# A change to a kernel

A Trainium2 kernel in Tile. Each change is traced through the code before it is run; then its result is given, and at the end why.

## The inputs

From the reference program:

~~~python
D_MODEL = 2048
BATCH = 1
SEQ = 512
DEPTH = 1
CTX_LEN = 256
GRID_W = 64
HEAD_DIM = 128
D_GDN = 3 * D_MODEL // 8
D_HYENA = D_MODEL // 4
D_MLSTM = 3 * D_MODEL // 8
D_MIX = D_GDN + D_HYENA + D_MLSTM
GDN_HEADS = D_GDN // HEAD_DIM
MLSTM_HEADS = D_MLSTM // HEAD_DIM
GDN_CONV = 5
HYENA_ORDER = 2
HYENA_CONV = 3
FILTER_EMB = 33
FILTER_BANDS = (FILTER_EMB - 1) // 2
FILTER_HIDDEN = 64
DECAY_TARGET = 1e-2
FAST_DECAY_PCT = 0.3
SLOW_DECAY_PCT = 1.5
MIN_DECAY = math.log(DECAY_TARGET) / SLOW_DECAY_PCT
MAX_DECAY = math.log(DECAY_TARGET) / FAST_DECAY_PCT
CHUNK = 64
NORM_EPS = 1e-6
IN_SPLITS = (3 * D_GDN, D_GDN, 4 * GDN_HEADS, 3 * D_HYENA, D_HYENA, 3 * D_MLSTM, D_MLSTM, D_MLSTM, 4 * MLSTM_HEADS)
D_IN = sum(IN_SPLITS)
kernel_name = "hymba_gdn_hyena_mlstm_flow_block"
~~~

The reference program's inputs, by name, type and shape:

~~~text
x: float32 [1, 512, 2048]
c: float32 [1, 2048]
ctx: float32 [1, 256, 2048]
c_ctx: float32 [2048]
norm_w: float32 [1, 2048]
mod_w: float32 [1, 2048, 6144]
mod_b: float32 [1, 6144]
w_in: float32 [1, 2048, 9008]
gdn_conv: float32 [1, 5, 2304]
gdn_a_log: float32 [1, 2, 6]
gdn_dt_bias: float32 [1, 2, 6]
gdn_norm: float32 [1, 128]
hy_conv: float32 [1, 3, 1536]
hy_w1: float32 [1, 33, 64]
hy_b1: float32 [1, 64]
hy_freq: float32 [1, 64]
hy_w2: float32 [1, 64, 64]
hy_b2: float32 [1, 64]
hy_w3: float32 [1, 64, 2048]
hy_skip: float32 [1, 2, 512]
ml_gate_bias: float32 [1, 4, 6]
ml_norm: float32 [1, 128]
w_out: float32 [1, 2048, 2048]
final_norm: float32 [2048]
~~~

## The kernel

This version passes the check below. Parts that the changes do not touch are left out, as marked.

~~~python
import math
from contextlib import ExitStack
import numpy as np
import concourse.bass as bass
import concourse.tile as tile
from concourse import mybir
from concourse._compat import with_exitstack
F32 = mybir.dt.float32
F32R = mybir.dt.float32r
I32 = mybir.dt.int32
U8 = mybir.dt.uint8
AF = mybir.ActivationFunctionType
ALU = mybir.AluOpType
AX = mybir.AxisListType
D = 2048
KT = D // 128
SEQ = 512
CTX = 256
TOK = SEQ + CTX
NT = TOK // 128
NC_ = CTX // 128
NL = SEQ // 128
H = 6
NHY = 4
GRID = 64
EPS = 1e-6
BIG = 1.0e30
UNITS = 2 * NT
B3 = 4
RB = 2
GB = 4
R3 = 1
HP_OFF = 0
HP_PREP = 0
HP_SCAN = 0
HP_W = 0
LA = 0
L1 = 0.3
LINV = 36.0
LL = 2.0
LG = 8.0
LM = 0.5
LC = 6.0
LK = 2.5
LN = 14.0
WB = 5
Y0 = 3
B2 = 5
NF = 3
def _split(c):
    c = np.asarray(c, np.float64)
    f = np.ascontiguousarray(c.astype(np.float32))
    def rnd(a):
        b = np.ascontiguousarray(a.astype(np.float32)).view(np.uint32).astype(np.uint64)
        b = (b + 0x7FF + ((b >> 12) & 1)) & 0xFFFFF000
        return b.astype(np.uint32).view(np.float32).reshape(a.shape)
    hi = rnd(f)
    lo = rnd((c - hi.astype(np.float64)))
    return hi, lo
# ... lines 60 to 107 left out
GQ = 0
GZ = 2304
GAB = GZ + 768
HP = GAB + 24
HZ = HP + 1536
MQ = HZ + 512
MO = MQ + 2304
MZ = MO + 768
MG = MZ + 768
def _tiles():
    t = [HZ + 128 * NF]
    for h in range(H + 2):
        if h < H:
# ... lines 121 to 132 left out
NTILES = 67
def _pack(i):
# ... lines 135 to 154 left out
    o["wt"] = c(a).reshape(NTILES, 2, 128, 1024)
    o["wf"] = c(w[:, HZ:HZ + 128 * NF].reshape(KT, 128, 128 * NF))
    r6 = np.arange(6)
    gcols = np.concatenate([GAB + r6, GAB + 6 + r6, MG + 6 + r6, MG + 18 + r6,
# ... lines 159 to 172 left out
    o["w1"] = c(np.tile(g["hy_w1"][0], (1, 2)))
    o["b1"] = c(np.tile(np.stack([g["hy_b1"][0], g["hy_b2"][0], g["hy_freq"][0]], 1), (2, 1)))
    o["w2"] = c(np.tile(g["hy_w2"][0], (1, 2)))
# ... lines 176 to 183 left out
def block_kernel(ctx: ExitStack, tc: tile.TileContext, io, out, dbg=None):
    nc = tc.nc
    PE, ACT, DVE, POOL, SP = nc.tensor, nc.scalar, nc.vector, nc.gpsimd, nc.sync
    dbg = dbg or {}
    def dump(name, ap):
        if name in dbg:
            SP.dma_start(out=dbg[name], in_=ap)
    const = ctx.enter_context(tc.tile_pool(name="const", bufs=1))
    wp = ctx.enter_context(tc.tile_pool(name="wp", bufs=WB))
    pss = ExitStack()
    ps = pss.enter_context(tc.tile_pool(name="ps", bufs=1, space=bass.MemoryType.PSUM))
    dr = ctx.enter_context(tc.tile_pool(name="dr", bufs=1, space=bass.MemoryType.DRAM))
    def bank(tag, bufs, name=None):
        return ps.tile([128, 512], F32, tag=tag, bufs=bufs, name=name or tag)
    def p_ml():
        return bank("ml", 2)
    def p_mc():
        return bank("mc", 1)
    def p_acc():
        return bank("st", 3)
    def p_st():
        return bank("st", 3)
    def p_s():
        return bank("s", 2)
    def cload(name, shape, dt=F32, bc=False):
        t = const.tile(shape, dt, name="c_" + name)
        src = io[name]
        if bc:
            src = src.to_broadcast(shape)
        SP.dma_start(out=t, in_=src)
        return t
    cc = cload("cc", [128, 2 * KT])
    matv = io["mats"].rearrange("p (a b) -> p a b", a=4)
    ident = const.tile([128, 128], F32, name="ident")
    SP.dma_start(out=ident, in_=matv[:, 0])
    ones = const.tile([128, 128], F32, name="ones")
    POOL.memset(ones, 1.0)
    scol = const.tile([128, KT], F32, name="scol")
    def split_hi_lo(hi, lo, src, hi_src=None):
        ACT.activation(out=hi, in_=src, func=AF.Copy)
        DVE.tensor_tensor(out=lo, in0=src, in1=hi.bitcast(F32), op=ALU.subtract)
    def cond_cols(pool):
        th = pool.tile([128, 2 * KT], F32, name="th")
        hf = pool.tile([128, 2 * KT], F32, name="hf")
        DVE.tensor_single_scalar(out=hf, in_=cc, scalar=0.5, op=ALU.mult)
        ACT.activation(out=th, in_=hf, func=AF.Tanh)
        s = pool.tile([128, KT, 32], F32, name="s32")
        POOL.memset(s, 0.0)
        DVE.scalar_tensor_tensor(out=s[:, :, 0:2], in0=th.rearrange("p (k c) -> p k c", c=2), scalar=1.0,
                                 in1=hf.rearrange("p (k c) -> p k c", c=2), op0=ALU.add, op1=ALU.mult)
        return s
    def mod_block(b, pool, s32, tag, bufs):
        acc = p_st()
        for j in range(4):
            src = io["mw"][b, j]
            m = wp.tile([128, 1024], F32, tag="raw", bufs=RB, name="mw")
            SP.dma_start(out=m, in_=src[:, :1024])
            mm = [m[:, :512], m[:, 512:]]
            for g, tg in ((2, "whi"), (3, "wlo")):
                m = wp.tile([128, 512], F32, tag=tg, name="mw")
                SP.dma_start(out=m, in_=src[:, 512 * g:512 * g + 512])
                mm.append(m)
            for g in range(4):
                PE.matmul(acc[32 * g:32 * g + 32], s32[:, 4 * g + j, :], mm[g],
                          start=(j == 0), stop=(j == 3), tile_position=(0, 32 * g))
        mr = pool.tile([128, 512], F32, tag=tag, name="mr", bufs=bufs)
        ACT.activation(out=mr, in_=acc, func=AF.Copy)
        return mr
    def mm3(o, ah, al, bh, bl, start, stop):
        PE.matmul(o, ah, bh, start=start, stop=False)
        PE.matmul(o, ah, bl, start=False, stop=False)
        PE.matmul(o, al, bh, start=False, stop=stop)
    def rsqrt(pool, y, v, shape, tag, bufs):
        i = pool.tile(shape, I32, tag=tag, bufs=bufs, name="rs_i")
        DVE.tensor_single_scalar(out=i, in_=v.bitcast(I32), scalar=1, op=ALU.arith_shift_right)
        DVE.tensor_scalar(out=i, in0=i, scalar1=-1, scalar2=0x5F3759DF, op0=ALU.mult, op1=ALU.add)
        t = pool.tile(shape, F32, tag=tag, bufs=bufs, name="rs_t")
        src = i.bitcast(F32)
        for it in range(3):
            DVE.tensor_tensor(out=t, in0=src, in1=src, op=ALU.mult)
            DVE.tensor_tensor(out=t, in0=t, in1=v, op=ALU.mult)
            DVE.tensor_scalar(out=t, in0=t, scalar1=-0.5, scalar2=1.5, op0=ALU.mult, op1=ALU.add)
            DVE.tensor_tensor(out=y, in0=src, in1=t, op=ALU.mult)
            src = y
    wcount = [0]
    def w_pieces(src, n=1024, step=512, pool=None):
        raw = wp.tile([128, 1024], F32, tag="raw", bufs=RB, name="raw")
        SP.dma_start(out=raw[:, :n], in_=src)
        out_ = []
        for o in range(0, n, step):
# ... lines 274 to 277 left out
            hi = q.tile([128, 512], F32R, tag="whi", name="whi")
            lo = q.tile([128, 512], F32R, tag="wlo", name="wlo")
# ... lines 280 to 284 left out
    xp = xps.enter_context(tc.tile_pool(name="xp", bufs=1))
    cxs = ExitStack()
    cxp = cxs.enter_context(tc.tile_pool(name="cxp", bufs=1, side="right"))
    xh = xp.tile([128, KT, SEQ], F32R, name="xh")
    ch = cxp.tile([128, KT, CTX], F32R, name="ch")
    xl, cl = [None] * KT, [None] * KT
    def x_slot(lat, dt):
        if lat:
            return xp.tile([128, SEQ], dt, tag="xs", bufs=KT, name="xs")
        return cxp.tile([128, CTX], dt, tag="cs", bufs=KT, name="cs")
    hspec = dr.tile([2, 2, 4, 128, 512], F32, name="hspec")
    zd = dr.tile([KT, 128, SEQ], F32, name="zd")
    gt_d = dr.tile([1, D], F32, name="gt_d")
    yraw = dr.tile([KT, 128, SEQ], F32, name="yraw")
    rows_d = dr.tile([2 * H, 768], F32, name="rows_d")
    mrow_d = dr.tile([2 * H, SEQ], F32, name="mrow_d")
    ends_d = dr.tile([1, 2 * UNITS * H], F32, name="ends_d")
    with ExitStack() as st:
        sc0 = st.enter_context(tc.tile_pool(name="sc0", bufs=1, side="right"))
        sel = sc0.tile([128, 2], F32, name="sel")
        SP.dma_start(out=sel, in_=io["sel"])
        nw = sc0.tile([128, KT], F32, name="nw")
        SP.dma_start(out=nw, in_=io["nw"])
        mb = sc0.tile([128, 2, KT], F32, name="mb")
        SP.dma_start(out=mb, in_=io["mb"].rearrange("p (a k) -> p a k", a=2))
        shv = sc0.tile([128, KT, 2], F32, name="shv")
        scv = sc0.tile([128, KT, 2], F32, name="scv")
        s32 = cond_cols(sc0)
        DVE.tensor_copy(scol, s32[:, :, 0])
        sx0 = st.enter_context(tc.tile_pool(name="sx0", bufs=1, side="right"))
        sp0 = st.enter_context(tc.tile_pool(name="s0", bufs=1, side="right"))
        featsT = sp0.tile([33, SEQ], F32, tag="b2", bufs=B2, name="featsT")
        SP.dma_start(out=featsT, in_=io["featsT"])
        w1 = sp0.tile([33, 128], F32, name="w1")
        SP.dma_start(out=w1, in_=io["w1"])
        w2 = sp0.tile([64, 128], F32, name="w2")
        SP.dma_start(out=w2, in_=io["w2"])
        bf = sp0.tile([128, 3], F32, name="bf")
        SP.dma_start(out=bf, in_=io["b1"])
        alt = sp0.tile([128, 2], F32, name="alt")
        SP.dma_start(out=alt, in_=io["alt"])
        nde = sp0.tile([128, 4], F32, name="nde")
        SP.dma_start(out=nde, in_=io["ndelta"])
        tpos = sp0.tile([128, SEQ], F32, name="tpos")
# ... lines 329 to 338 left out
        for f in range(2):
            m = sp0.tile([128, 2, 4, 128], F32R, name=f"hc{f}")
            POOL.dma_start(out=m, in_=io["hc"][f].rearrange("p (a k c) -> p a k c", a=2, k=4).bitcast(F32R))
            hc.append(m)
        acc = sx0.tile([128, TOK], F32, name="acc")
        for k in range(KT):
            sq = sx0.tile([128, TOK], F32, tag="b3", bufs=4, name="sq") if k else acc
# ... lines 346 to 353 left out
        ms = sx0.tile([128, TOK], F32, tag="b3", bufs=4, name="ms")
# ... lines 355 to 357 left out
        def modulation(b):
            mr = mod_block(b, sc0, s32, "mr", 2)
            pt = p_s()
            for j in range(4):
                PE.matmul(pt[:, 2 * j:2 * j + 2], mr[:, 128 * j:128 * j + 128], sel, start=True, stop=True)
            ks = slice(2 * b, 2 * b + 2)
            for w, dst in ((0, shv), (1, scv)):
                DVE.tensor_tensor(out=dst[:, ks, :], in0=pt[:, 4 * w:4 * w + 4].rearrange("p (k c) -> p k c", c=2),
                                  in1=mb[:, w, ks].unsqueeze(2).to_broadcast([128, 2, 2]), op=ALU.add)
            DVE.scalar_tensor_tensor(out=scv[:, ks, :], in0=scv[:, ks, :], scalar=1.0,
                                     in1=nw[:, ks].unsqueeze(2).to_broadcast([128, 2, 2]),
                                     op0=ALU.add, op1=ALU.mult)
        def modulate(b):
            for k in range(2 * b, 2 * b + 2):
                u = sx0.tile([128, TOK], F32, tag="b3", bufs=4, name="xu")
                for o0, n, src, hi, lo, cond in ((0, SEQ, xr, xh, xl, 0), (SEQ, CTX, cr, ch, cl, 1)):
                    uu = u[:, o0:o0 + n]
                    DVE.scalar_tensor_tensor(out=uu, in0=src[k], scalar=scv[:, k, cond:cond + 1],
                                             in1=rb[:, o0:o0 + n], op0=ALU.mult, op1=ALU.mult)
                    ACT.activation(out=hi[:, k, :], in_=uu, func=AF.Identity, bias=shv[:, k, cond:cond + 1])
                    lo[k] = x_slot(cond == 0, F32R)
                    DVE.scalar_tensor_tensor(out=lo[k], in0=uu, scalar=shv[:, k, cond:cond + 1],
                                             in1=hi[:, k, :].bitcast(F32), op0=ALU.add, op1=ALU.subtract)
        pgl, pgc = p_ml(), p_mc()
        pz = [p_ml()] + [p_st() for _ in range(NF - 1)]
        def first_weights(b):
            graw = sc0.tile([128, 96], F32, tag="graw", bufs=2, name="graw")
            SP.dma_start(out=graw, in_=io["wg"][:, 96 * b:96 * b + 96])
            gw = sc0.tile([128, 2, 96], F32R, tag="gw", bufs=2, name="gw")
            split_hi_lo(gw[:, :, 0:48], gw[:, :, 48:96], graw.rearrange("p (k c) -> p k c", k=2))
            return gw, [w_pieces(io["wf"][2 * b + i], 128 * NF, 128 * NF)[0] for i in range(2)]
        def first_products(b, gw, ws):
            for i, (hi, lo) in enumerate(ws):
                k = 2 * b + i
                f, l = k == 0, k == KT - 1
                for o, xh_, xl_ in ((pgl, xh[:, k], xl[k]), (pgc[:, :CTX], ch[:, k], cl[k])):
                    if f:
                        PE.matmul(o[:96], gw[:, i], xh_, start=True, stop=False)
                    PE.matmul(o[:48], gw[:, i, 0:48], xl_, start=False, stop=False)
                    if not f:
                        PE.matmul(o[:96], gw[:, i], xh_, start=False, stop=l)
                for j in range(NF):
                    wh, wl = hi[:, 128 * j:128 * j + 128], lo[:, 128 * j:128 * j + 128]
                    PE.matmul(pz[j], wh, xh[:, k], start=f, stop=False)
                    PE.matmul(pz[j], wh, xl[k], start=False, stop=False)
                    PE.matmul(pz[j], wl, xh[:, k], start=False, stop=l)
        fws = {}
        for b in range(8):
            modulation(b)
            fws[b] = first_weights(b)
            if b:
                modulate(b - 1)
                first_products(b - 1, *fws[b - 1])
        modulate(7)
        first_products(7, *fws[7])
        for j in range(NF):
            th = sx0.tile([128, TOK], F32, tag="b3", bufs=4, name="zt0")[:, :SEQ]
# ... lines 415 to 418 left out
        def sin_layer(src_ps, bcol):
            v = sp0.tile([128, SEQ], F32, tag="b2", bufs=B2, name="sinv")
            DVE.tensor_scalar(out=v, in0=src_ps, scalar1=bf[:, bcol:bcol + 1], scalar2=bf[:, 2:3],
                              op0=ALU.add, op1=ALU.mult)
            n = sp0.tile([128, SEQ], F32, tag="b2", bufs=B2, name="sinn")
# ... lines 424 to 434 left out
            hT = sp0.tile([128, SEQ], F32, tag="b2", bufs=B2, name="sinh")
            ACT.activation(out=hT, in_=v, func=AF.Sin)
            return hT
        p = p_s()
        PE.matmul(p, w1, featsT, start=True, stop=True)
        h1 = sin_layer(p, 0)
        p = p_s()
        PE.matmul(p, w2, h1[:64], start=True, stop=True)
        h2 = sin_layer(p, 1)
        dump("h2", h2[:64])
        h2h = sp0.tile([128, SEQ], F32R, name="h2h")
        ACT.activation(out=h2h, in_=h2, func=AF.Copy)
        h2l = sp0.tile([64, SEQ], F32R, name="h2l")
        DVE.tensor_tensor(out=h2l, in0=h2[:64], in1=h2h[:64].bitcast(F32), op=ALU.subtract)
        for hb in range(2):
            for o in range(2):
                w3r = sp0.tile([128, 2, 256], F32, tag="w3r", bufs=1, name="w3r")
# ... lines 452 to 454 left out
                w3 = sp0.tile([128, 2, 256], F32R, tag="w3", bufs=2, name="w3")
                ACT.activation(out=w3, in_=w3r, func=AF.Copy)
                DVE.tensor_tensor(out=w3[64:], in0=w3r[64:], in1=w3[64:].bitcast(F32), op=ALU.subtract)
                ph = [[sp0.tile([128, 4, 256], F32R, tag=f"p{l}{s}", name="ph") for l in range(2)] for s in range(2)]
                for c in range(2):
                    j = 2 * hb + c
                    win = sp0.tile([128, SEQ], F32, tag="b2", bufs=B2, name="win")
                    ACT.activation(out=win, in_=tpos, func=AF.Exp, scale=nde[:, j:j + 1])
                    hw, rs = [], sp0.tile([128, 2], F32, tag="rs", bufs=2, name="rs")
                    for d in range(2):
                        pf = p_s()
                        cs = slice(128 * c, 128 * c + 128)
                        PE.matmul(pf, w3[:, d, cs], h2h, start=True, stop=False)
                        PE.matmul(pf, w3[:64, d, cs], h2l, start=False, stop=True)
                        hh = sp0.tile([128, SEQ], F32, tag="b2", bufs=B2, name="hw")
                        DVE.tensor_tensor(out=hh, in0=pf, in1=win, op=ALU.mult)
                        ab = sp0.tile([128, SEQ], F32, tag="b2", bufs=B2, name="habs")
# ... lines 472 to 476 left out
                    h0n = sp0.tile([128, SEQ], F32, tag="b2", bufs=B2, name="h0n")
                    DVE.tensor_single_scalar(out=h0n, in_=hw[0], scalar=rs[:, 0:1], op=ALU.mult)
                    hs = sp0.tile([128, 2, SEQ], F32, tag="hs", bufs=1, name="hs")
# ... lines 480 to 484 left out
                    for s in range(2):
                        pt = p_s()
                        for k in range(4):
                            PE.transpose(pt[:, 128 * k:128 * k + 128], hs[:, s, k // 2::2][:, 128 * (k % 2):128 * (k % 2) + 128], ident)
                        split_hi_lo(ph[s][0][:, :, 128 * c:128 * c + 128], ph[s][1][:, :, 128 * c:128 * c + 128],
                                    pt.rearrange("p (k c) -> p k c", k=4))
                for s in range(2):
                    for f in range(2):
                        m = hc[f]
                        pf = p_s()
                        for e in range(2):
                            for k in (2 * e, 2 * e + 1):
                                mm3(pf[:, 256 * e:256 * e + 256], m[:, 0, k], m[:, 1, k], ph[s][0][:, k],
                                    ph[s][1][:, k], k % 2 == 0, k % 2 == 1)
                        od = sp0.tile([128, 256], F32, tag="od", bufs=2, name="od")
                        ACT.activation(out=od, in_=pf[:, 256:], func=AF.Copy, scale=1.0 if s == 0 else alt[:, 0:1])
                        hv = sp0.tile([128, 2, 256], F32, tag="hv", bufs=2, name="hv")
# ... lines 502 to 534 left out
    def pieces_of(n, i):
        if n < NTILES and (n, i) not in ahead:
            ahead[n, i] = w_pieces(io["wt"][n, i])
        return ahead.get((n, i))
    def main_steps(with_ctx):
        n = tcount[0]
        tcount[0] += 1
        pieces = pieces_of(n, 0) + pieces_of(n, 1)
        pl = p_ml()
        pc = p_mc() if with_ctx else None
        for i, cost in enumerate(product(pieces, 128, pl, pc)):
            if i % 8 == LA:
                pieces_of(n + 1, i // 8)
            yield cost
        return pl, pc
    def run(steps):
        while True:
            try:
                next(steps)
            except StopIteration as e:
                return e.value
    def main_tile(with_ctx):
        return run(main_steps(with_ctx))
# ... lines 558 to 583 left out
    gp = gps.enter_context(tc.tile_pool(name="gp", bufs=1, reuse_waits="tile"))
    T72 = NT * 2 * H
    bet = gp.tile([128, NT, 12], F32, name="bet")
    ngc = gp.tile([128, NT, 12], F32, name="ngc")
    negc = gp.tile([128, NT, 12], F32, name="negc")
    egc = gp.tile([128, NT, 12], F32, name="egc")
    wint = gp.tile([128, NT, 12], F32, name="wint")
    kend = gp.tile([128, NT, 12], F32, name="kend")
    gend = gp.tile([128, NT, 12], F32, name="gend")
    am = gp.tile([128, NT, 12], F32, name="am")
    wend = gp.tile([128, NT, 12], F32, name="wend")
    emm = gp.tile([128, NT, 12], F32, name="emm")
    mdec = gp.tile([128, 2 * UNITS * H // 2], F32, name="mdec")
    with ExitStack() as st:
        g0 = st.enter_context(tc.tile_pool(name="g0", bufs=1, side="right", reuse_waits="tile"))
        triu = g0.tile([128, 128], F32, name="triu")
        SP.dma_start(out=triu, in_=matv[:, 1])
        tril = g0.tile([128, 128], F32, name="tril")
        SP.dma_start(out=tril, in_=matv[:, 2])
        gr = g0.tile([96, TOK], F32, name="gr")
        ACT.activation(out=gr[:, :CTX], in_=pgc[:96, :CTX], func=AF.Copy)
        ACT.activation(out=gr[:, CTX:], in_=pgl[:96], func=AF.Copy)
        bias = g0.tile([128, 48], F32, name="bias")
# ... lines 607 to 610 left out
        ealog = g0.tile([128, 12], F32, name="ealog")
        SP.dma_start(out=ealog, in_=io["alog"].to_broadcast([128, 12]))
        ACT.activation(out=ealog, in_=ealog, func=AF.Exp)
        ga = g0.tile([128, NT, 48], F32, name="ga")
        for t0, n in ((0, 4), (4, 2)):
            pt = p_s()
            for t in range(n):
                PE.transpose(pt[:, 96 * t:96 * t + 96], gr[:, 128 * (t0 + t):128 * (t0 + t) + 128], ident[:96, :96])
            pv = pt[:, :96 * n].rearrange("p (t c) -> p t c", t=n)
            DVE.tensor_tensor(out=ga[:, t0:t0 + n], in0=pv[:, :, 0:48], in1=bias.unsqueeze(1).to_broadcast([128, n, 48]),
                              op=ALU.add)
            DVE.tensor_tensor(out=ga[:, t0:t0 + n], in0=ga[:, t0:t0 + n], in1=pv[:, :, 48:96], op=ALU.add)
        u = g0.tile([128, NT, 24], F32, name="u24")
        DVE.tensor_copy(u[:, :, 0:12], ga[:, :, 0:12])
        DVE.tensor_single_scalar(out=u[:, :, 12:24], in_=ga[:, :, 12:24], scalar=-1.0, op=ALU.mult)
        e = g0.tile([128, NT, 24], F32, name="e24")
        DVE.scalar_tensor_tensor(out=e, in0=u, scalar=-1.0, in1=u, op0=ALU.mult, op1=ALU.min)
        ACT.activation(out=e, in_=e, func=AF.Exp)
        d2 = g0.tile([128, NT, 24], F32, name="d24")
# ... lines 630 to 632 left out
        z = g0.tile([128, NT, 24], F32, name="z24")
        DVE.tensor_tensor(out=z, in0=e, in1=e, op=ALU.mult)
        pw = g0.tile([128, NT, 24], F32, name="p24")
# ... lines 636 to 642 left out
        gl = g0.tile([128, NT, 24], F32, name="gl")
# ... lines 644 to 650 left out
        DVE.reciprocal(out=bet, in_=bet)
        pcs = p_s()
        pcv = pcs[:, :NT * 24].rearrange("p (t c) -> p t c", t=NT)
        for d, tri in ((0, triu), (1, tril)):
# ... lines 655 to 658 left out
        cs = g0.tile([128, NT, 24], F32, name="cs")
        DVE.tensor_copy(cs, pcv)
        pts = p_s()
        ptv = pts[:, :NT * 12].rearrange("p (t c) -> p t c", t=NT)
        PE.matmul(ptv, ones, gl[:, :, 0:12], start=True, stop=True)
# ... lines 664 to 672 left out
        mut = g0.tile([128, NT, 12], F32, name="mut")
        pmt = p_s()
        muend = g0.tile([H, 2, 2, NT], F32, name="muend")
        for d in range(2):
            grow = g0.tile([H, TOK], F32, name="grow", bufs=2)
            arow = g0.tile([H, TOK], F32, name="arow", bufs=2)
            brow = g0.tile([H, TOK], F32, name="brow", bufs=2)
            for src, dst in ((gc, grow), (am, arow), (bc, brow)):
                for t0, n in ((0, 4), (4, 2)):
                    pr = p_st()
                    for t in range(n):
                        PE.transpose(pr[:H, 128 * t:128 * t + 128], src[:, t0 + t, 6 * d:6 * d + 6], ident)
                    ACT.activation(out=dst[:, 128 * t0:128 * (t0 + n)], in_=pr[:H, :128 * n], func=AF.Copy)
            POOL.dma_start(out=rows_d[6 * d:6 * d + 6, :], in_=grow)
            mu = g0.tile([H, TOK], F32, name="mu", bufs=2)
            zr = g0.tile([H, 128], F32, name="zr")
# ... lines 689 to 707 left out
            mr2 = g0.tile([H, SEQ], F32, name="mr2", bufs=2)
# ... lines 709 to 713 left out
        eb = g0.tile([128, 2, H, 2, NT], F32, name="eb")
# ... lines 715 to 744 left out
    s1 = s1s.enter_context(tc.tile_pool(name="s1", bufs=1, side="right", reuse_waits="tile"))
    gcw = gp.tile([128, 18, 5], F32, name="gcw")
    SP.dma_start(out=gcw, in_=io["gconv"].rearrange("p (a b) -> p a b", a=18))
    DVE.tensor_single_scalar(out=gcw, in_=gcw, scalar=0.5, op=ALU.mult)
    mask = gp.tile([128, UNITS, 32], U8, name="mask")
    mk = s1.tile([128, 32], F32, tag="junk", bufs=1, name="mk")
    SP.dma_start(out=mk, in_=io["mask"])
    DVE.tensor_copy(mask, mk.unsqueeze(1).to_broadcast([128, UNITS, 32]))
    Uu = gp.tile([128, UNITS, 32], F32, name="Uu")
    POOL.memset(Uu, 0.0)
    def evac(pl, pc):
        raw = s1.tile([128, TOK], F32, tag="raw3", bufs=R3, name="raw3")
        if pc is not None:
            ACT.activation(out=raw[:, :CTX], in_=pc[:, :CTX], func=AF.Copy)
        ACT.activation(out=raw[:, CTX:], in_=pl, func=AF.Copy)
        return raw
# ... lines 761 to 777 left out
    def gdn_in(n, nm, with_ctx):
        pl, pc = yield from main_steps(with_ctx)
        raw = evac(pl, pc)
        a0 = 0 if with_ctx else CTX
        o = s1.tile([128, TOK - a0], F32, tag=nm, bufs=1 if nm == "vT" else 2, name=nm)
        conv(o, raw, gcw[:, n], with_ctx)
        ACT.activation(out=raw[:, a0:], in_=o, func=AF.Tanh)
        DVE.scalar_tensor_tensor(out=o, in0=raw[:, a0:], scalar=1.0, in1=o, op0=ALU.add, op1=ALU.mult)
        return o
    G64 = s1.tile([128, NT, 64], F32, name="G64")
    POOL.memset(G64, 0.0)
    QS = [slice(32 * q, 32 * q + 32) for q in range(4)]
    def invert(MF):
        Mc = s1.tile([128, UNITS, 32], F32, tag="Mc", name="Mc")
# ... lines 792 to 794 left out
        Mb = s1.tile([128, NT, 32], F32, tag="Y", name="Mb")
        DVE.transpose(out=Mb.rearrange("p u c -> p (u c)"), in_=Mc[:, NT:].rearrange("p u c -> p (u c)"))
        mblk = dr.tile([2, NT, 128, 32], F32, tag="mblk", bufs=2, name="mblk")
        ublk = dr.tile([2, 2, NT, 4, 16, 16], F32, tag="ublk", bufs=2, name="ublk")
        ACT.dma_start(out=mblk[0].rearrange("c p i -> p c i"), in_=Mc[:, 0:NT])
        ACT.dma_start(out=mblk[1].rearrange("c p i -> p c i"), in_=Mb)
        W = s1.tile([96, 16, 16], F32, tag="W16", name="W16")
# ... lines 802 to 805 left out
        U = s1.tile([96, 16, 16], F32, tag="U16", name="U16")
# ... lines 807 to 809 left out
        X = s1.tile([96, 64], F32, tag="X16", name="X16")
        T = s1.tile([96, 512], F32, tag="yo", bufs=1, name="T16")
        def blk(t, s, r0, c0, dims, off=0):
            o = (r0 * 16 + c0) * s + off
            w = t.rearrange("p r c -> p (r c)")[:, o:o + 1]
            st_ = {"a": [2 * s * 17, 8 // s], "r": [16, s], "c": [1, s], "0": [0, s]}
            return bass.AP(tensor=w.tensor, offset=w.offset, ap=[list(w.ap[0])] + [st_[x] for x in dims])
# ... lines 817 to 849 left out
        def tr():
            t = s1.tile([128, UNITS, 32], F32, tag="Ul", bufs=1, name="Ul")
            DVE.transpose(out=t.rearrange("p u c -> p (u c)"), in_=Uu.rearrange("p u c -> p (u c)"))
            return t
        Ul = tr()
        yield 0, LINV
        py = p_s()
        pv = py[:, :UNITS * 32].rearrange("p (u c) -> p u c", c=32)
        for u in range(UNITS):
# ... lines 859 to 863 left out
        Y = s1.tile([128, UNITS, 32], F32, tag="Y", name="Y")
        ACT.activation(out=Y, in_=pv, func=AF.Copy)
        pz = p_s()
        pv = pz[:, :UNITS * 32].rearrange("p (u c) -> p u c", c=32)
        for u in range(UNITS):
# ... lines 869 to 872 left out
        U32 = s1.tile([128, UNITS, 32], F32, tag="Mc", name="U32")
        POOL.tensor_copy(U32, Uu)
        DVE.copy_predicated(out=U32, mask=mask, data=pv)
        L32 = s1.tile([128, UNITS, 32], F32, tag="Ul", bufs=1, name="L32")
        DVE.transpose(out=L32.rearrange("p u c -> p (u c)"), in_=U32.rearrange("p u c -> p (u c)"))
        fw, bw = slice(0, NT), slice(NT, UNITS)
        def Uc(Q, u):
            return U32[Q, u] if u < NT else L32[Q, u]
        def Lc(Q, u):
            return L32[Q, u] if u < NT else U32[Q, u]
        for q, Q in enumerate(QS):
            C = slice(32 * (q % 2), 32 * (q % 2) + 32)
# ... lines 885 to 887 left out
        yield 0, 3 * LL
        py = p_s()
        pv = py[:, :NT * 32].rearrange("p (u c) -> p u c", c=32)
        for c in range(NT):
# ... lines 892 to 896 left out
        Y = s1.tile([128, NT, 32], F32, tag="Y", name="Y")
        ACT.activation(out=Y, in_=pv, func=AF.Copy)
        yield 0.8, LL
        pv0, pv1 = (p_s()[:, :NT * 32].rearrange("p (u c) -> p u c", c=32) for _ in range(2))
        for c in range(NT):
            for e in (0, 2):
# ... lines 903 to 909 left out
        for q, Q in enumerate(QS):
            r = q ^ 1
            R = QS[r]
# ... lines 913 to 920 left out
        A, B = slice(0, 64), slice(64, 128)
        py = p_s()
        pv = py[:, :NT * 64].rearrange("p (u c) -> p u c", c=64)
        for c in range(NT):
            for u, a, b, pa, pb in ((c, A, B, 0, 64), (NT + c, B, A, 64, 0)):
                PE.matmul(pv[b, c], MF[u // NT][a, c, b], G64[a, c], start=True, stop=True, tile_position=(pa, pb))
        Y = s1.tile([128, NT, 64], F32, tag="Y", name="Y")
        ACT.activation(out=Y, in_=pv, func=AF.Copy)
        yield 1.0, LL
        pz = p_s()
        pv = pz[:, :NT * 64].rearrange("p (u c) -> p u c", c=64)
        for c in range(NT):
# ... lines 933 to 937 left out
    def head_norm(o_sb, eps_ap, eps_imm, ss, kt_out, bank):
        v = s1.tile([128, NL], F32, tag="hn_v", bufs=2, name="hn_v")
# ... lines 940 to 943 left out
        r = s1.tile([128, NL], F32, tag="hn_r", bufs=2, name="hn_r")
# ... lines 945 to 947 left out
        yield 0, LN
        pt = bank()
        for t in range(NL):
            PE.transpose(pt[:, 128 * t:128 * t + 128], o_sb[:, t], ident)
        yo = s1.tile([128, SEQ], F32, tag="yo", bufs=1, name="yo")
        ACT.activation(out=yo, in_=pt, func=AF.Copy)
        POOL.dma_start(out=yraw[kt_out], in_=yo)
        yield 0.6, 0.0
    def gdn_prep(h, kT, vT, qT):
        G = {}
        for i in range(3):
            for d in range(2):
                g = s1.tile([128, 2, 128], F32, tag="G", bufs=GB, name="G")
# ... lines 961 to 966 left out
        kt = s1.tile([128, NT, 128], F32, tag="kt", bufs=2, name="kt")
        vr = s1.tile([128, NT, 128], F32, tag="vr", bufs=2, name="vr")
        ssk = s1.tile([128, NT], F32, tag="ssk", bufs=2, name="ssk")
        junk = s1.tile([128, 128], F32, tag="junk", bufs=1, name="junk")
        for t0, n in ((0, 4), (4, 2)):
            pt = p_s()
            for t in range(n):
                PE.transpose(pt[:, 128 * t:128 * t + 128], kT[:, 128 * (t0 + t):128 * (t0 + t) + 128], ident)
            DVE.tensor_copy(kt[:, t0:t0 + n], pt[:, :128 * n].rearrange("p (t c) -> p t c", c=128))
            for t in range(t0, t0 + n):
                ACT.activation(out=junk[:, :128], in_=kt[:, t], func=AF.Square, accum_out=ssk[:, t:t + 1])
            yield 0.15 * n, 0.0
        DVE.tensor_single_scalar(out=ssk, in_=ssk, scalar=EPS, op=ALU.add)
        rk = s1.tile([128, NT], F32, tag="rk", bufs=2, name="rk")
        rsqrt(s1, rk, ssk, [128, NT], "rsq", 4)
        nk = s1.tile([128, NT], F32, tag="nk", bufs=2, name="nk")
        DVE.tensor_tensor(out=nk, in0=ssk, in1=rk, op=ALU.mult)
        DVE.tensor_tensor(out=rk, in0=rk, in1=rk, op=ALU.mult)
        dd = s1.tile([128, 2, NT], F32, tag="dd", bufs=2, name="dd")
        DVE.tensor_tensor(out=dd, in0=bet.rearrange("p t (d h) -> p d t h", d=2)[:, :, :, h],
                          in1=rk.unsqueeze(1).to_broadcast([128, 2, NT]), op=ALU.mult)
        nd = s1.tile([128, 2, NT], F32, tag="nd", bufs=2, name="nd")
        DVE.tensor_single_scalar(out=nd, in_=dd, scalar=-1.0, op=ALU.mult)
        qsq = s1.tile([128, SEQ], F32, tag="yo", bufs=1, name="qsq")
        ACT.activation(out=qsq, in_=qT, func=AF.Square)
        yield 0, 2.0
        pq = p_s()
        for t in range(NL):
            PE.matmul(pq[:, t:t + 1], qsq[:, 128 * t:128 * t + 128], ones[:, 0:1], start=True, stop=True)
        eq = s1.tile([128, NL], F32, tag="eq", bufs=2, name="eq")
        DVE.tensor_scalar(out=eq, in0=pq[:, :NL], scalar1=EPS, scalar2=128.0 * EPS, op0=ALU.add, op1=ALU.mult)
        yield 0.3, LK
        MF = [s1.tile([128, NT, 128], F32, tag="big3", bufs=B3, name="M") for _ in range(2)]
        AT = s1.tile([128, 2, NL, 128], F32, tag="AT", bufs=2, name="AT")
        for t in range(NT):
            pk = p_s()
            kc = kT[:, 128 * t:128 * t + 128]
            PE.matmul(pk[:, 0:128], kc, kc, start=True, stop=True)
            if t >= NC_:
                PE.matmul(pk[:, 128:256], kc, qT[:, 128 * (t - NC_):128 * (t - NC_) + 128], start=True, stop=True)
            for d in range(2):
                ex = s1.tile([128, 128], F32, tag="ex", bufs=2, name="ex")
# ... lines 1009 to 1017 left out
        for t0, n in ((0, 4), (4, 2)):
            pt = p_s()
            for t in range(n):
                PE.transpose(pt[:, 128 * t:128 * t + 128], vT[:, 128 * (t0 + t):128 * (t0 + t) + 128], ident)
            for t in range(n):
                ACT.activation(out=vr[:, t0 + t], in_=pt[:, 128 * t:128 * t + 128], func=AF.Copy,
                               scale=nk[:, t0 + t:t0 + t + 1])
            yield 0.15 * n, 0.0
# ... lines 1026 to 1029 left out
    def gdn_scan(h, kT, qT, kt, vr, dd, eq, AT, MF):
        S = [None, None]
        o_sb = s1.tile([128, NL, 128], F32, tag="osb", bufs=1, name="osb")
        ss = s1.tile([128, NL], F32, tag="ss", bufs=2, name="ss")
        junk = s1.tile([128, 128], F32, tag="junk", bufs=1, name="junk")
        for n in range(NT):
            ts_ = [n, (1, 0, 5, 4, 3, 2)[n]]
            pp = [p_st() for _ in range(2)]
            r = [vr[:, t] for t in ts_]
            uu, s = [None, None], [None, None]
            for d, t in enumerate(ts_):
                if S[d] is not None:
                    PE.matmul(pp[d][:, 0:128], kT[:, 128 * t:128 * t + 128], S[d], start=True, stop=True)
                    r[d] = s1.tile([128, 128], F32, tag="r", bufs=2, name="r")
# ... lines 1044 to 1046 left out
            for d, t in enumerate(ts_):
                PE.matmul(pp[d][:, 128:256], MF[d][:, t], r[d], start=True, stop=True)
                uu[d] = s1.tile([128, 128], F32, tag=f"u{d}", bufs=2, name="u")
                DVE.tensor_single_scalar(out=uu[d], in_=pp[d][:, 128:256], scalar=dd[:, d, t:t + 1], op=ALU.mult)
                yield 0.22, L1
            for d, t in enumerate(ts_):
                if n + 1 < NT:
                    ke = s1.tile([128, 128], F32, tag="ke", bufs=2, name="ke")
# ... lines 1055 to 1057 left out
                    s[d] = s1.tile([128, 128], F32, tag=f"S{d}", bufs=2, name="S")
# ... lines 1059 to 1080 left out
            S = s
        if h == 0:
            dump("o_gdn", o_sb.rearrange("p t c -> p (t c)"))
        yield from head_norm(o_sb, eq, None, ss, h, p_st)
    def z_tile(k):
        pl, _ = yield from main_steps(False)
        th = s1.tile([128, SEQ], F32, tag="zt", bufs=2, name="zt")
        ACT.activation(out=th, in_=pl, func=AF.Tanh, scale=0.5)
        DVE.scalar_tensor_tensor(out=th, in0=th, scalar=1.0, in1=pl, op0=ALU.add, op1=ALU.mult)
        POOL.dma_start(out=zd[k], in_=th)
    heads = H if "one" not in dbg else 1
    came, prepared, scanned = {}, {}, set()
    def gdn_head(h):
        kT = yield from gdn_in(3 * h, "kT", True)
        qT = yield from gdn_in(3 * h + 1, "qT", False)
        vT = yield from gdn_in(3 * h + 2, "vT", True)
        if h == 0:
            dump("kT", kT)
            dump("qT", qT)
        came[h] = (kT, vT, qT), clock[0] + LC
    def preps():
        for h in range(heads):
            yield lambda: h in came and clock[0] >= came[h][1] and (h < 2 or h - 2 in scanned)
            prepared[h] = yield from gdn_prep(h, *came[h][0])
    def scans():
        for h in range(heads):
            yield lambda: h in prepared
            yield from gdn_scan(h, *prepared[h])
            scanned.add(h)
    def gdn_tiles():
        yield from z_tile(6 + NF)
        for h in range(heads + 2):
            if h < heads:
                yield from gdn_head(h)
            if 0 < h <= heads:
                yield from z_tile(h - 1)
                yield from z_tile(9 + h)
# ... lines 1118 to 1129 left out
    def ml_in(nm, with_ctx, func, scale):
        pl, pc = yield from main_steps(with_ctx)
        a0 = 0 if with_ctx else CTX
        o = s1.tile([128, TOK - a0], F32, tag=nm, bufs=1 if nm == "vT" else 2, name=nm)
        if with_ctx:
            ACT.activation(out=o[:, :CTX], in_=pc[:, :CTX], func=func, scale=scale)
        ACT.activation(out=o[:, CTX - a0:], in_=pl, func=func, scale=scale)
        return o
    def ml_scan(h, kT, vT, qT, oT):
        rows = []
        for d in range(2):
            g = s1.tile([128, NL, 128], F32, tag="big3", bufs=B3, name="mrow")
# ... lines 1142 to 1144 left out
        kt = s1.tile([128, NT, 128], F32, tag="kt", bufs=2, name="kt")
        v1 = s1.tile([128, NT, 129], F32, tag="vr", bufs=2, name="v1")
        POOL.memset(v1[:, :, 128:129], 1.0)
        for src, dst in ((kT, kt), (vT, v1)):
            for t0, n in ((0, 4), (4, 2)):
                pt = p_s()
                for t in range(n):
                    PE.transpose(pt[:, 128 * t:128 * t + 128], src[:, 128 * (t0 + t):128 * (t0 + t) + 128], ident)
                ACT.activation(out=dst[:, t0:t0 + n, 0:128], in_=pt[:, :128 * n].rearrange("p (t c) -> p t c", c=128),
                               func=AF.Copy)
                yield 0.15 * n, 0.0
# ... lines 1156 to 1159 left out
        PT = s1.tile([128, 2, NL, 128], F32, tag="AT", bufs=2, name="PT")
        for j in range(NL):
            t = j + NC_
            pk = p_s()
            PE.matmul(pk[:, 0:128], kT[:, 128 * t:128 * t + 128], qT[:, 128 * j:128 * j + 128], start=True, stop=True)
            for d in range(2):
                ex = s1.tile([128, 128], F32, tag="ex", bufs=2, name="ex")
# ... lines 1167 to 1169 left out
        o_sb = s1.tile([128, NL, 128], F32, tag="osb", bufs=1, name="osb")
        Cn = [None, None]
        for n in range(NT):
            for d in range(2):
                t = n if d == 0 else (1, 0, 5, 4, 3, 2)[n]
                col = 6 * d + h
                pp = p_st()
                last = n + 1 == NT
                if not last:
                    ke = s1.tile([128, 128], F32, tag="ke", bufs=2, name="ke")
# ... lines 1180 to 1187 left out
                if not last:
                    s = s1.tile([128, 129], F32, tag=f"S{d}", bufs=2, name="Cn")
# ... lines 1190 to 1195 left out
                if t >= NC_:
                    nm = s1.tile([128, 129], F32, tag="r", bufs=2, name="nm")
# ... lines 1198 to 1200 left out
                    dn = s1.tile([128, 1], F32, tag="dn", bufs=2, name="dn")
# ... lines 1202 to 1210 left out
                yield (0.22 if t < NC_ else 0.44 if last else 0.66), LM
        pt = p_s()
        for j in range(NL):
            PE.transpose(pt[:, 128 * j:128 * j + 128], oT[:, 128 * j:128 * j + 128], ident)
        if h == 0:
            dump("h_ml", o_sb.rearrange("p t c -> p (t c)"))
        DVE.scalar_tensor_tensor(out=o_sb.rearrange("p t c -> p (t c)"), in0=pt, scalar=1.0,
                                 in1=o_sb.rearrange("p t c -> p (t c)"), op0=ALU.add, op1=ALU.mult)
        ss = s1.tile([128, NL], F32, tag="ss", bufs=2, name="ss")
        junk = s1.tile([128, 128], F32, tag="junk", bufs=1, name="junk")
        for j in range(NL):
            ACT.activation(out=junk, in_=o_sb[:, j], func=AF.Square, accum_out=ss[:, j:j + 1])
        yield from head_norm(o_sb, None, 4.0 * EPS, ss, 10 + h, p_s)
    def residual_gate():
        for b in range(4):
            acc = s1.tile([128, 512], F32, tag="raw3", bufs=R3, name="gacc")
            for j in range(8):
                m = wp.tile([128, 1024], F32, tag="raw", bufs=RB, name="mg")
# ... lines 1229 to 1236 left out
                if j < 7:
                    yield 0, LG
            pg = p_s()
            PE.matmul(pg[0:1], ones[:, 0:1], acc, start=True, stop=True)
            m = wp.tile([128, 1024], F32, tag="raw", bufs=RB, name="mbt")
# ... lines 1242 to 1246 left out
    def ml_tiles():
        for h in range(heads):
            kT = yield from ml_in("kT", True, AF.Copy, float(np.float32(128.0 ** -0.5)))
            qT = yield from ml_in("qT", False, AF.Copy, 1.0)
            vT = yield from ml_in("vT", True, AF.Copy, 1.0)
            oT = yield from ml_in("zt", False, AF.Tanh, 0.5)
            mcame[h] = (kT, vT, qT, oT), clock[0] + 1.0
    def ml_scans():
        for h in range(heads):
            yield lambda: h in mcame and clock[0] >= mcame[h][1]
            yield from ml_scan(h, *mcame[h][0])
    def gates_row():
        yield lambda: 0 in mcame
        yield from residual_gate()
    def fill():
        yield from gdn_fill
        yield from ml_tiles()
# ... lines 1264 to 1272 left out
    yp0 = ctx.enter_context(tc.tile_pool(name="yp0", bufs=1, side="right", reuse_waits="tile"))
    s2s = ExitStack()
    s2 = s2s.enter_context(tc.tile_pool(name="s2", bufs=1, side="right", reuse_waits="tile"))
    hcw = s2.tile([128, 12, 3], F32, name="hcw")
    SP.dma_start(out=hcw, in_=io["hconv"].rearrange("p (a b) -> p a b", a=12))
    skip = s2.tile([128, 2, 4], F32, name="skip")
    SP.dma_start(out=skip, in_=io["skip"].rearrange("p (a b) -> p a b", a=2))
    iv = []
    for f in range(4):
        t = s2.tile([128, 2, 2, 256], F32R, name=f"iv{f}")
        POOL.dma_start(out=t, in_=io["iv"][f].rearrange("p (a b t) -> p a b t", a=2, b=2).bitcast(F32R))
        iv.append(t)
    yv = s2.tile([128, NHY, SEQ], F32, name="yv")
    def hy_in(n, dst):
        pl, _ = main_tile(False)
        raw = s2.tile([128, TOK], F32, tag="hraw", bufs=1, name="hraw")
        ACT.activation(out=raw[:, CTX:], in_=pl, func=AF.Copy)
        w = hcw[:, n]
        DVE.tensor_single_scalar(out=dst, in_=raw[:, CTX:], scalar=w[:, 1:2], op=ALU.mult)
        ry = dst.rearrange("p (r c) -> p r c", c=GRID)
        rr = raw[:, CTX:].rearrange("p (r c) -> p r c", c=GRID)
        for j, o in ((0, -1), (2, 1)):
            l, r = max(0, -o), max(0, o)
            DVE.scalar_tensor_tensor(out=ry[:, :, l:GRID - r], in0=rr[:, :, l + o:GRID - r + o],
                                     scalar=w[:, j:j + 1], in1=ry[:, :, l:GRID - r], op0=ALU.mult, op1=ALU.add)
    def fold(ap):
        return ap[:, :, 256:512][:, :, ::-1]
    def long_conv(o, gates):
        for hb in range(2):
            y2 = yv[:, 2 * hb:2 * hb + 2]
            eo = s2.tile([128, 2, 2, 256], F32, tag="eo", name="eo")
# ... lines 1304 to 1306 left out
            for s in range(2):
                pt = p_s()
                for k in range(2):
                    for c in range(2):
                        PE.transpose(pt[:, 256 * k + 128 * c:256 * k + 128 * c + 128],
                                     eo[:, s, c, 128 * k:128 * k + 128], ident)
                hi = s2.tile([128, 2, 256], F32R, tag=f"eh{s}", name="eh")
                lo = s2.tile([128, 2, 256], F32R, tag=f"el{s}", name="el")
                split_hi_lo(hi, lo, pt.rearrange("p (k c) -> p k c", k=2))
                sp.append((hi, lo))
            O = [[s2.tile([128, 4, 256], F32R, tag=f"O{a}{b}", name="O") for b in range(2)] for a in range(2)]
            for f in range(4):
                m = s2.tile([128, 2, 2, 2, 128], F32R, tag="fw", bufs=2, name="fw")
                POOL.dma_start(out=m, in_=io["fw"][f].rearrange("p (a b k c) -> p a b k c", a=2, b=2, k=2).bitcast(F32R))
                hs = s2.tile([128, 2, 256], F32, tag="hs", bufs=2, name="hs")
# ... lines 1322 to 1324 left out
                for a in range(2):
                    p = p_s()
                    for k in range(2):
                        mm3(p[:, :256], m[:, a, 0, k], m[:, a, 1, k], sp[a][0][:, k], sp[a][1][:, k], k == 0, k == 1)
                    pr.append(p[:, :256])
                tt = [s2.tile([128, 256], F32, tag="tt", bufs=4, name="tt") for _ in range(4)]
# ... lines 1331 to 1338 left out
            for c in range(2):
                j = 2 * hb + c
                pr = []
                for a in range(2):
                    p = p_s()
                    for f in range(4):
                        cs = slice(128 * c, 128 * c + 128)
# ... lines 1346 to 1348 left out
                bs = s2.tile([128, 256], F32, tag="bs", name="bs")
                ACT.activation(out=bs, in_=pr[1], func=AF.Copy)
                cv = s2.tile([128, 512], F32, tag="cv", name="cv")
# ... lines 1352 to 1361 left out
    for j in range(4):
        g = s2.tile([128, SEQ], F32, tag="xg", bufs=6, name="xg")
# ... lines 1364 to 1368 left out
    for j in range(4):
        g = s2.tile([128, SEQ], F32, tag="xg", bufs=6, name="xg")
# ... lines 1371 to 1376 left out
    hnw = yp0.tile([128, 3], F32, name="hnw")
# ... lines 1378 to 1384 left out
    def y_operand(k, pool):
        yr = yp0.tile([128, SEQ], F32, tag="yr", bufs=2, name="yr3")
        POOL.dma_start(out=yr, in_=yraw[k])
        zt = yp0.tile([128, SEQ], F32, tag="zt", bufs=2, name="zt3")
        ACT.dma_start(out=zt, in_=zd[k])
        w = hnw[:, 0:1] if k < 6 else hnw[:, 2:3] if k < 10 else hnw[:, 1:2]
        DVE.scalar_tensor_tensor(out=yr, in0=yr, scalar=w, in1=zt, op0=ALU.mult, op1=ALU.mult)
        yh[k] = pool.tile([128, SEQ], F32R, tag="yh", bufs=Y0 if pool is yp0 else KT - Y0, name="yh")
        yl[k] = pool.tile([128, SEQ], F32R, tag="yl", bufs=Y0 if pool is yp0 else KT - Y0, name="yl")
        split_hi_lo(yh[k], yl[k], yr)
# ... lines 1395 to 1399 left out
    po = ctx.enter_context(tc.tile_pool(name="po", bufs=8, space=bass.MemoryType.PSUM, reuse_waits="tile"))
    yp = ctx.enter_context(tc.tile_pool(name="yp", bufs=1, reuse_waits="tile"))
    s3 = ctx.enter_context(tc.tile_pool(name="s3", bufs=1, side="right", reuse_waits="tile"))
    gtb = s3.tile([128, D], F32, name="gtb")
    POOL.dma_start(out=gtb, in_=gt_d.to_broadcast([128, D]))
    fnb = s3.tile([128, D], F32, name="fnb")
    POOL.dma_start(out=fnb, in_=io["fnw"].to_broadcast([128, D]))
    res = s3.tile([128, NL, D], F32, name="res")
    ss = s3.tile([128, NL, 4], F32, name="ss3")
    def w_cols(cb, pool=None):
        for p_ in pairs:
            for w in w_pieces(io["wo"][cb, p_], pool=pool):
                yield w
    def y_product(o, k, t, w):
        wh, wl = w
        ts_ = slice(128 * t, 128 * t + 128)
        f, l = k == ks[0], k == ks[-1]
        PE.matmul(o, yh[k][:, ts_], wh, start=f, stop=False)
        PE.matmul(o, yh[k][:, ts_], wl, start=False, stop=False)
        PE.matmul(o, yl[k][:, ts_], wh, start=False, stop=l)
    def residual(o, t, cb):
        cs = slice(512 * cb, 512 * cb + 512)
        xt = s3.tile([128, 512], F32, tag="xt", bufs=3, name="xt")
        SP.dma_start(out=xt, in_=io["xtok"][128 * t:128 * t + 128, cs])
        rs = res[:, t, cs]
        DVE.tensor_tensor(out=rs, in0=o, in1=gtb[:, cs], op=ALU.mult)
        DVE.tensor_tensor(out=rs, in0=rs, in1=xt, op=ALU.add)
        ACT.activation(out=xt, in_=rs, func=AF.Square, accum_out=ss[:, t, cb:cb + 1])
        POOL.tensor_tensor(out=rs, in0=rs, in1=fnb[:, cs], op=ALU.mult)
    def po_tile():
        return po.tile([128, 512], F32, tag="po", name="po")
    for cb in range(3):
        pt = [po_tile() for _ in range(NL)]
        for k, w in zip(ks, w_cols(cb)):
            if k not in yh:
# ... lines 1435 to 1439 left out
    wq = ctx.enter_context(tc.tile_pool(name="wq", bufs=KT - WB, side="right", reuse_waits="tile"))
    ws = list(w_cols(3, wq))
    for t in range(NL):
# ... lines 1443 to 1446 left out
        v = s3.tile([128, 1], F32, tag="fv", bufs=2, name="fv")
        DVE.tensor_reduce(out=v, in_=ss[:, t], op=ALU.add, axis=AX.X)
        DVE.tensor_scalar(out=v, in0=v, scalar1=1.0 / D, scalar2=EPS, op0=ALU.mult, op1=ALU.add)
        r = s3.tile([128, 1], F32, tag="fr", bufs=2, name="fr")
# ... lines 1451 to 1458 left out
def kernel(**inputs):
# ... lines 1460 to 1466 left out
    for name, a in arrays.items():
        feed[f"in_{name}_dram"] = a
        io[name] = nc.dram_tensor(f"in_{name}_dram", a.shape, mybir.dt.from_np(a.dtype), kind="ExternalInput").ap()
    out = nc.dram_tensor("out_0_dram", (SEQ, D), F32, kind="ExternalOutput").ap()
# ... lines 1471 to 1475 left out
~~~

## The check

Each version is built for the chip and then run in the instruction-level simulator with its race detector on. The run must end, and the outputs must be finite and agree with the reference within bounds. A version can fail by a data race, a semaphore race, a deadlock, NaN or inf, wrong values, a read of memory that it has not written, or a refusal by the build. The simulator fills memory that was never written with NaN and refuses most reads of bytes that still belong to an earlier tile. Tile gives a tile its slot at its first write; tiles of one tag take their slots in the order in which the code first writes them, while other ready work may be reordered; a deadlock over slots is found when the kernel is built. The race detector takes semaphore waits and drains, with what follows from them, as order. Queue order serves between TensorE's matmuls and transposes, except in the row-tile case below; on another engine it does not order a compute instruction's write after an earlier compute instruction's read, whatever the distance. It also counts as data races, when nothing orders them, two engines on one PSUM bank and 32-partition quadrant, reads included; two matmuls from different row tiles of one tiling mode into one bank and quadrant; and two Pool instructions in which different Q7 cores both read or both write the same 16 partitions, the cores being counted from each operand's start partition. A wait on an engine's compute instruction covers its earlier compute instructions. Most reads of SBUF or PSUM bytes last written under another tensor's name are refused, padding included.

## Change 1, to the kernel above

~~~diff
--- before.py
+++ after.py
@@ -46,7 +46,7 @@
 WB = 5
 Y0 = 3
 B2 = 5
-NF = 3
+NF = 2
 def _split(c):
     c = np.asarray(c, np.float64)
     f = np.ascontiguousarray(c.astype(np.float32))
@@ -357,7 +357,7 @@
         rsqrt(sx0, rb, ms, [128, TOK], "b3", 4)
         def modulation(b):
             mr = mod_block(b, sc0, s32, "mr", 2)
-            pt = p_s()
+            pt = p_st()
             for j in range(4):
                 PE.matmul(pt[:, 2 * j:2 * j + 2], mr[:, 128 * j:128 * j + 128], sel, start=True, stop=True)
             ks = slice(2 * b, 2 * b + 2)
~~~

### Trace

1. Hunk by hunk.
- `NF = 3` becomes `NF = 2`. It feeds `_tiles` (`t = [HZ + 128 * NF]`), `o["wf"]`, the `pz` list, the `wf` pieces, the `for j in range(NF)` loops, and, in places, the index of `z_tile(6 + NF)`.
- In `modulation`, `pt = p_s()` becomes `pt = p_st()`: the 8-column result moves from tag "s" (2 banks) to tag "st" (3 banks).

2. PSUM tag "st" under both hunks. Before: `pz` took one "ml" and two "st", leaving one "st" for `acc` of `mod_block`. After: `pz = [p_ml()] + [p_st() for _ in range(NF - 1)]` takes one "ml" and one "st", leaving two. First writes in code order are acc0, pt0, acc1, pt1, then `pz[1]` in `first_products(0)`, then acc2, pt2, up to acc7, pt7. Can a slot be missing?
- acc0 and pt0 take two slots, acc1 the third. acc0 is released by `ACT.activation(out=mr, in_=acc, ...)`, which comes before the pt0 matmuls.
- pt0 is released by the two DVE adds into `shv` and `scv`. `pz[1]` can take any slot released by acc0, pt0 or acc1.
- Middle trip b=4: `pz[1]` holds one, acc4 and pt4 use the other two. Neither release waits on `pz`.
- Last trip b=7 is the same. `pz[1]` ends after the `zt0` loop. No cycle forms.

3. Is the new `pt` legal? Four matmuls write `pt[:, 2j:2j+2]`, each `start=True, stop=True`, on 128 partitions. The Trainium skill's PSUM page says a first_mm clears bits over the bank but no data, so the earlier columns survive; nothing accumulates there. `pt` is a tile of its own bank, separate from the open groups of `pz[1]`. The DVE reads of `pt[:, 0:4]` and `pt[:, 4:8]` touch only columns 0 to 7, all written under this name. This place closes.

4. Shapes of the first weights. `w[:, HZ:HZ + 256].reshape(KT, 128, 256)` has 2048 x 256 elements, which fits. `w_pieces(io["wf"][...], 256, 256)` loads `raw[:, :256]`, and `range(0, 256, 256)` gives one piece. `hi[:, 128*j:128*j+128]` with j = 0, 1 stays in columns 0..255. The body of the pieces is partly left out, but the earlier call used the same form with 384. Space shrinks in no harmful way.

5. Count of weight tiles. Columns outside the gates: 2304 + 768 + 1536 + 512 + 2304 + 768 + 768 = 8960, which is 70 tiles. With NF=3, 70 - 3 = 67 = `NTILES`. With NF=2, 68 tiles remain, yet `NTILES = 67` is unchanged. `_tiles` begins with the single entry `[HZ + 128 * NF]`, now HZ+256. In the old version the other 66 were 18 GDN inputs, 6 GDN gates, 6 mLSTM gates, 12 Hyena inputs and 24 mLSTM inputs. So HZ+384 appears to be in no list: it was the single seed entry, and the seed is now HZ+256. The rest of `_tiles` is not printed, but the fixed 67 agrees with one seed.

6. Which rows of `zd` get written? `zd` has KT = 16 blocks.
- The first pass gives NF blocks. Its store is in the left-out lines 415 to 418; with NF=3 it had to cover 6, 7, 8, now 6 and 7.
- `yield from z_tile(6 + NF)` formerly wrote `zd[9]`; now it writes `zd[8]`, matching weights HZ+256.
- `z_tile(h - 1)` for h = 1 gives 0, for h = 3 gives 2, for h = 6 gives 5.
- `z_tile(9 + h)` for h = 1 gives 10, for h = 6 gives 15.
- The union is 0..5, 6, 7, 8, 10..15. Block 9 has no printed writer.

7. Who reads block 9? `y_operand` runs for every k used in the output product, and `w = ... hnw[:, 2:3] if k < 10` includes k = 9. `ACT.dma_start(out=zt, in_=zd[k])` with k = 9 therefore reads 128 x 512 fp32 of DRAM that was never written. Then `DVE.scalar_tensor_tensor(out=yr, in0=yr, scalar=w, in1=zt, ...)` multiplies it in. Could Tile stop the build? The tile `zd` has other writers; only the bytes of block 9 are unwritten.

8. Does the tile stream stay aligned? `tcount` still counts 67 `main_steps`: one seed plus 66. `n < NTILES` still bounds the prefetch. No out-of-range weight access or hang follows. Lines 1118 to 1129 are left out, but nothing there was needed for block 9 before, since `z_tile(6 + NF)` already supplied it.

9. Weighing. The move of `pt` is sound, and the smaller NF frees a bank of "st". The missing fourth Hyena gate tile is met on every schedule: `zd[9]` is read without a write. Filled with NaN, it would also spoil the output, but the unwritten read comes first. The forecast is a failure by a read of never-written memory, with NaN as the alternative label.

Verdict before the run: it reads memory that it has not written, or goes out of bounds (chance of passing: 4 in 100).

### Result

The version produced NaN or inf.

~~~text
NonfiniteError: zd_82 has 65536 nan elements, 100%
~~~

## Trying a fix

Steps 5 to 7 found this fault. The 65536 elements in the message match one 128 x 512 block of `zd`, block 9, all NaN. A repair must supply the tile at HZ+384, its place in the weight stream, the count and its store.

~~~diff
--- before.py
+++ after.py
@@ -116,5 +116,5 @@
 MG = MZ + 768
 def _tiles():
-    t = [HZ + 128 * NF]
+    t = [HZ + 128 * j for j in range(NF, NHY)]
     for h in range(H + 2):
         if h < H:
@@ -131,5 +131,5 @@
         t.append(HP + 512 + 128 * j)
     return t
-NTILES = 67
+NTILES = 66 + NHY - NF
 def _pack(i):
     f4 = np.float32
@@ -1109,5 +1109,6 @@
             scanned.add(h)
     def gdn_tiles():
-        yield from z_tile(6 + NF)
+        for k in range(6 + NF, 6 + NHY):
+            yield from z_tile(k)
         for h in range(heads + 2):
             if h < heads:
~~~

The list now opens with HZ+256 and HZ+384, `NTILES` is 68, and `z_tile` consumes them in that order into `zd[8]` and `zd[9]`; all 16 blocks then have a writer. Later tiles shift by one on both sides. The extra tile reuses two "ml" banks and two "zt" slots, so space does not grow. A left-out line that fixes a tile position or schedules by count is the remaining risk, judged small. Chance of passing: 88 in 100.

The patched version passed the check.

The run confirms that two streamed gates, with `NTILES` at 68, give every block of `zd` a writer; the patched version was not run on a chip. The patch cures the fault and keeps both hunks of the change, giving up no overlap that the printed lines show. No other printed place needs mending. The `pt` hunk passed together with the rest. The order in the left-out part of `_tiles` was never read, only borne out by the pass.

## Why change 1 failed

The rule that decides the case comes from the code: the first-pass blocks and the streamed Hyena blocks must together cover all four Hyena gates, and `NTILES` must equal the number of streamed tiles. Before the change, `NF = 3` gave 3 + 1 = 4, and the one streamed index was 9; nothing else protected these lines. The move of `pt` writes no block of `zd`.

A chip run was not made. By the code it would be harmed: block 9 would hold whatever DRAM contained, and `DVE.scalar_tensor_tensor(out=yr, in0=yr, scalar=w, in1=zt, ...)` multiplies it into the output operand.

The trace in hindsight. The trace found the cause: steps 5 to 7 decided it.

One label misses the result. Step 9 forecasts a failure by a read of never-written memory, with NaN as the alternative label. The read was there, but the run reported it as NaN elements on `zd` itself. The verdict line carries the same wrong label.

The other counts recompute: 18 + 6 + 6 + 12 + 24 = 66, plus one seed gives 67. Step 6 rested on left-out lines 415 to 418 for the first-pass store, and step 5 inferred the entries of `_tiles` after the printed seed; the pass of the patched version is consistent with both. The move of `pt` to "st" in step 2 also stands in the patched version, there with `NF = 2`. The trace named no second fault, and none showed.

To carry over. When a constant moves work between an early pass and a streamed loop, list every output block with its writer and compare the tile total with any fixed count such as `NTILES`, since a single-block handoff like `z_tile(6 + NF)` can cover just one value of the constant.
